# A change to a kernel

A Trainium2 kernel in raw Bass. Each change is traced through the code before it is run; then its result is given, and at the end why.

## The inputs

From the reference program:

~~~python
D_MODEL = 1024
BATCH = 1
SEQ = 512
DEPTH = 1
CTX_LEN = 256
GRID_W = 64
EPS = 1e-6
NEG_INF = -1e30
GDN_HEADS = 4
GDN_DK = 128
GDN_DV = 128
GDN_QKV = GDN_HEADS * (2 * GDN_DK + GDN_DV)
GDN_WIDTH = GDN_HEADS * GDN_DV
SHORT_CONV = 5
CHUNK = 64
ATT_HEADS = 8
ATT_KV_HEADS = 2
ATT_GROUP = ATT_HEADS // ATT_KV_HEADS
ATT_HD = 64
ATT_WIDTH = ATT_HEADS * ATT_HD
ATT_KV_WIDTH = ATT_KV_HEADS * ATT_HD
WINDOW = 128
ATT_BLOCK = 128
ROPE_BASE = 10000.0
AXIS_DIM = ATT_HD // 2
STATE_SIZES = (GDN_QKV, 2 * GDN_HEADS, 2 * GDN_HEADS, ATT_KV_WIDTH, ATT_KV_WIDTH)
REST_SIZES = (GDN_WIDTH, ATT_WIDTH, ATT_WIDTH, D_MODEL, D_MODEL)
N_STATE = GDN_QKV + 4 * GDN_HEADS + 2 * ATT_KV_WIDTH
N_IN = N_STATE + GDN_WIDTH + 2 * ATT_WIDTH + 2 * D_MODEL
DEPTH_2 = 2
PLE_DIM = 256
D_MIX = D_MODEL
MLA_HEADS = 8
MLA_NOPE = 64
MLA_ROPE = 32
MLA_V = 64
Q_LORA = 256
KV_LORA = 128
DIL_HEADS = 8
DIL_HEAD_DIM = 64
DIL_CONFIGS = ((128, 1), (512, 4), (2048, 16))
D_FF = 2816
NEG = -1e30
def setup_inputs(seed=0):
    out = dict(first_inputs(seed))
    for name, value in second_inputs(seed + 1).items():
        if name != "x":
            out[name + "_2"] = value
    return out
def setup_inputs(seed=0):
    import zlib
    import numpy as np
    out = dict(_drawn_inputs(seed))
    spreads = {}
    factors = {'ctx': 2.717,
     'norm_w': 8.0,
     'b_mod': 5.661,
     'a_log': 2.91,
     'gdn_norm_w': 26.702,
     'q_norm_w': 8.0,
     'k_norm_w': 8.0,
     'sink': 8.0,
     'q_norm_2': 58.76,
     'kv_norm_2': 29.912,
     'group_out_norm_2': 26.24,
     'norm_gains_2': 5.724}
    for name, (base, spread) in spreads.items():
        noise = np.random.default_rng([zlib.crc32(name.encode()), seed]).standard_normal(out[name].shape)
        drawn = base * np.exp(spread * noise) if base else spread * noise
        out[name] = jnp.asarray(drawn.astype(out[name].dtype))
    for name, factor in factors.items():
        out[name] = (out[name] * factor).astype(out[name].dtype)
    return out
~~~

## The kernel

This version passes the check below. Parts that the changes do not touch are left out, as marked.

~~~python
import itertools
import math
from contextlib import ExitStack, contextmanager
import concourse.bass as bass
import numpy as np
from concourse import mybir
F32 = mybir.dt.float32
F32R = mybir.dt.float32r
I32 = mybir.dt.int32
ALU = mybir.AluOpType
ACT = mybir.ActivationFunctionType
AX = mybir.AxisListType.X
P = 128
D = 1024
KD = D // P
SEQ = 512
# ... lines 17 to 33 left out
HD = 64
GK = 8
RAW = 4
# ... lines 37 to 39 left out
    at = 0
# ... lines 41 to 56 left out
        self.sem, self.base = sem, base
    def __call__(self, n):
        return self.sem, self.base + n
class Room:
    UNIT = SEQ * 4
    def __init__(self, kit, unit):
        self.kit, self.at = kit, kit.space + unit * self.UNIT
    def __call__(self, name, shape, dtype=F32):
        self.kit.placed += 1
        tensor = self.kit.nc.alloc_sbuf_tensor_at(f"{name}_at{self.kit.placed}", shape, dtype, offset=self.at)
        self.at += -(-4 * math.prod(shape[1:]) // 64) * 64
        return tensor
class Kit:
    SEMS = 39
    def __init__(self, nc, ctx, dram):
        self.nc, self.ctx, self.dram = nc, ctx, dram
        self.stage_no = 0
        self.granule = 0
        self.placed = 0
        self.counted = {}
        self.residual = ctx.enter_context(nc.sbuf_tensor("residual", [P, KD, SEQ], F32))
        self.sets = [[ctx.enter_context(nc.semaphore(f"set{s}_{i}")) for i in range(self.SEMS)] for s in range(2)]
        self.w_landed = [ctx.enter_context(nc.semaphore(f"w_landed{i}")) for i in range(RAW)]
        self.w_hi_ready = ctx.enter_context(nc.semaphore("w_hi_ready"))
        self.w_split = ctx.enter_context(nc.semaphore("w_split"))
        self.w_used = ctx.enter_context(nc.semaphore("w_used"))
        sb = lambda n, s, d=F32: ctx.enter_context(nc.sbuf_tensor(n, s, d))
        self.w_raw = sb("w_raw", [P, RAW, GK * P])
        self.small = sb("small", [P, SMALL_W])
        self.squares = sb("squares", [P, len(SQUARES), P])
        self.pairs = [ctx.enter_context(nc.psum_tensor(f"pair{i}", [P, 1024], F32)) for i in range(4)]
# ... lines 88 to 90 left out
        self.table_stored = ctx.enter_context(nc.semaphore("table_stored"))
        self.rope_table = nc.dram_tensor("rope_table", (P, 4, SEQ), F32, kind="Internal").ap()
    def par(self, name, a=0, b=None):
        at, width = SMALL[name]
        return self.small[:, at + a:at + (width if b is None else b)]
    def square(self, name):
# ... lines 97 to 103 stand in the diff
    def take(self, granules):
        self.granule += granules
        return self.granule - granules
    def split_ring(self, slots, sb):
        self.split = slots
        self.w_hi = sb("w_hi", [P, slots, GK, P], F32R)
        self.w_lo = sb("w_lo", [P, slots, GK, P], F32R)
    def w_fetch(self, eng, g):
        if g >= N_GRANULES:
            return
        if g >= RAW:
            eng.wait_ge(self.w_split, g - RAW + 1)
        slot = g % RAW
        eng.dma_start(self.w_raw[:, slot], self.dram["weights"][g]).then_inc(self.w_landed[slot], 16)
    def w_make_hi(self, eng, g):
        if g >= N_GRANULES:
            return
        slot = g % RAW
        eng.wait_ge(self.w_landed[slot], (g - slot) * (16 // RAW) + 16)
        if g >= self.split:
            eng.wait_ge(self.w_used, g - self.split + 1)
        eng.activation(self.w_hi[:, g % self.split].rearrange("p k n -> p (k n)"), self.w_raw[:, slot],
                       ACT.Copy).then_inc(self.w_hi_ready, 1)
    def w_make_lo(self, eng, g):
# ... lines 128 to 130 left out
        eng.tensor_tensor(self.w_lo[:, g % self.split].rearrange("p k n -> p (k n)"), self.w_raw[:, g % RAW],
                          self.w_hi[:, g % self.split].rearrange("p k n -> p (k n)").bitcast(F32),
                          ALU.subtract).then_inc(self.w_split, 1)
    def w_hi_half(self, eng, g, part):
        slot, c = g % RAW, slice(part * GK * P // 2, (part + 1) * GK * P // 2)
        if part == 0:
            eng.wait_ge(self.w_landed[slot], (g - slot) * (16 // RAW) + 16)
# ... lines 138 to 160 left out
def stage(kit):
# ... lines 162 to 165 left out
    with ExitStack() as ctx:
        if n:
            kit.nc.gpsimd.sem_clear(range(other[0].num, other[-1].num + 1))
        st = ctx.enter_context(kit.nc.Block(no_gpsimd_drain=True))
# ... lines 170 to 176 left out
    for _ in range(count):
        pe.matmul(kit.banks[bank][:, 0:HALF], kit.square("ones"), kit.squares[:, 0:2, :].rearrange("p a n -> p (a n)"),
                  start=True, stop=True)
class Normed:
    def __init__(self, kit, sem, buf, src, tiles, gain, rstd, hi, lo, shift=None, offset=None):
        self.buf, self.src, self.tiles, self.gain, self.rstd, self.offset = buf, src, tiles, gain, rstd, offset
        self.hi, self.lo, self.shift = hi, lo, shift
        self.scaled, self.rounded, self.rested = sem("scaled"), sem("rounded"), sem("rested")
    def dve_part(self, dve, first=0, last=None, behind=None):
        last = self.tiles if last is None else last
        def rest(t):
            dve.wait_ge(self.rounded, t + 1)
            if self.shift is None:
                dve.tensor_tensor(self.lo(t), self.buf[:, t % 2], self.hi(t).bitcast(F32),
                                  ALU.subtract).then_inc(self.rested, 1)
            else:
                dve.scalar_tensor_tensor(self.lo(t), self.buf[:, t % 2], self.shift(t), self.hi(t).bitcast(F32), ALU.add,
                                         ALU.subtract).then_inc(self.rested, 1)
        for t in range(first, last):
# ... lines 196 to 200 left out
            elif self.gain(t) is None:
                dve.tensor_tensor(self.buf[:, t % 2], self.src(t), self.rstd(t), ALU.mult).then_inc(self.scaled, 1)
# ... lines 203 to 210 left out
    def act_part(self, act, first=0, last=None):
        last = self.tiles if last is None else last
        for t in range(first, last):
            act.wait_ge(self.scaled, t + 1)
            if self.shift is None:
                act.activation(self.hi(t), self.buf[:, t % 2], ACT.Copy).then_inc(self.rounded, 1)
            else:
                act.activation(self.hi(t), self.buf[:, t % 2], ACT.Identity, bias=self.shift(t)).then_inc(self.rounded, 1)
def cols(half):
    return slice(half * HALF, (half + 1) * HALF)
class Entry:
# ... lines 222 to 227 left out
        self.kit, self.g0, self.gain, self.delta_gain, self.leave = kit, g0, gain, delta_gain, leave
        self.partial = kit.exit_work[:, 0]
        self.hi, self.lo = kit.h
# ... lines 231 to 238 left out
    def dve_tiles(self, dve, makes, inverse_at):
        kit, x = self.kit, self.kit.residual
# ... lines 241 to 250 left out
        def rest(n):
            c, t = cols(n // KD), n % KD
            dve.wait_ge(*self.rounded(n + 1))
            dve.scalar_tensor_tensor(self.lo[:, t, c], x[:, t, c], self.gain(t), self.hi[:, t, c].bitcast(F32), ALU.mult,
                                     ALU.subtract).then_inc(self.h_ready.sem, 1)
# ... lines 256 to 268 left out
    def act_round(self, act, half, t):
# ... lines 270 to 272 left out
        act.activation(self.hi[:, t, c], x[:, t, c], ACT.Copy, scale=self.gain(t)).then_inc(self.rounded.sem, 1)
# ... lines 274 to 278 left out
    def act_partial(self, act, half):
        act.wait_ge(*self.summed(2 * half + 2))
        act.activation(self.partial[:, cols(half)], self.kit.banks[self.SUM_BANK[half]][:, 0:HALF],
                       ACT.Copy).then_inc(self.part_copied.sem, 1)
# ... lines 283 to 290 left out
        half, second = divmod(batch, 2)
# ... lines 292 to 301 left out
        kit, (half, t) = self.kit, divmod(n, KD)
# ... lines 303 to 329 left out
        kit, leave = self.kit, self.leave
# ... lines 331 to 340 left out
        for half in range(2):
# ... lines 342 to 361 left out
        kit, leave = self.kit, self.leave
# ... lines 363 to 373 left out
class Exit:
# ... lines 375 to 377 left out
        self.kit, self.factor, self.ends, self.full = kit, factor, ends, KD - len(ends)
# ... lines 379 to 388 left out
    def act_squares(self, act, half):
        for t, src, ready in self.ends:
            act.wait_ge(*self.out_added(t - 2))
            act.wait_ge(*ready(half))
            act.activation(self.sq[:, t % 2, cols(half)], src(half), ACT.Square).then_inc(self.out_squared.sem, 1)
# ... lines 394 to 422 left out
        for i, (t, _, _) in enumerate(self.ends):
# ... lines 424 to 427 left out
    at = (layer * NORMS + norm) * KD
# ... lines 429 to 431 left out
        self.kit, self.delta_gain, self.leave = kit, delta_gain, leave
# ... lines 433 to 436 left out
        for half in range(2):
# ... lines 438 to 446 left out
        for half in range(2):
# ... lines 448 to 455 left out
        kit, x = self.kit, self.kit.residual
        for half in range(2):
# ... lines 458 to 522 left out
        self.kit, self.pos_int, self.pos, self.ang, self.turns, self.half = kit, pos_int, pos, ang, turns, half
# ... lines 524 to 536 left out
        kit, step, n = self.kit, self.step, 0
# ... lines 538 to 575 left out
def spread_columns(kit, pe, columns, blocks, bank=1):
# ... lines 577 to 582 left out
        self.kit, self.src, self.width, self.blocks, self.bank = kit, src, width, width // P, bank
# ... lines 584 to 621 left out
class Modulation:
    def __init__(self, kit, sem, name, g0, parts, bank, rows, turned_pair):
        self.kit, self.g0, self.parts, self.bank, self.rows, self.pair = kit, g0, parts, bank, rows, turned_pair
# ... lines 625 to 627 left out
        kit, g = self.kit, self.g0 + n
# ... lines 629 to 646 left out
    def dve_biased(self, dve, mod, first):
        dve.wait_ge(self.turned, 1)
        bias = self.kit.par("b_mod").rearrange("p (a k) -> p a k", a=3)
        for j in range(self.parts):
            src = self.pair[:, 2 * j * P:2 * (j + 1) * P].rearrange("p (c q w) -> p q c w", c=2, q=4)[:, :, :, 0:2]
# ... lines 652 to 655 left out
def opening(kit, ctx_in, rstd_x, rstd_ctx, rstd_columns, spare, scaled_x):
    g0 = kit.take(16)
    q, k, v, qb, zb = spare
    with ExitStack() as ctx:
        sb = lambda n, s, d=F32: ctx.enter_context(kit.nc.sbuf_tensor(n, s, d))
# ... lines 661 to 667 left out
            of_ctx = Scales(kit, sem, "ctx", ctx_in, CTX, v[:, 0, 0:CTX], (v[:, 1, 0:CTX], v[:, 2, 0:CTX]), roots[:, 1],
                            ctx_columns, rstd_ctx, 6)
# ... lines 670 to 748 left out
def project_state(kit, h_x, h_ctx, q, k, v, plain, normed, spare):
# ... lines 750 to 753 left out
    with ExitStack() as ctx:
        with stage(kit) as (block, sem):
            drained, cleared = sem("drained"), sem("cleared")
# ... lines 757 to 839 left out
            def _(dve):
                def body(t):
# ... lines 842 to 848 left out
                    src, dst = padded[:, t % 2], conv[:, t % 2, 0:width]
# ... lines 850 to 863 left out
def heads_and_gates(kit, h, raw, tokens, heads, tables, loads, gate_cols, g):
# ... lines 865 to 882 left out
    with ExitStack() as ctx:
        sb = lambda n, s: ctx.enter_context(kit.nc.sbuf_tensor("hg_" + n, s, F32))
# ... lines 885 to 889 left out
        with stage(kit) as (block, sem):
            selected = sem("selected")
            drained, turned, side_read, k_copied = sem("drained"), sem("turned"), sem("side_read"), sem("k_copied")
            squared, summed, rooted, inverted = sem("squared"), sem("summed"), sem("rooted"), sem("inverted")
            spread, scaled, cleared, loaded = sem("spread"), sem("scaled"), sem("cleared"), sem("loaded")
            cos_done, sin_done, rotated = sem("cos_done"), sem("sin_done"), sem("rotated")
# ... lines 896 to 1123 left out
            def _(dve):
# ... lines 1125 to 1136 left out
                def scale(i):
                    src, _, gain = items[i]
# ... lines 1139 to 1233 left out
def window_attention(kit, items, o_tok, times, dst):
# ... lines 1235 to 1239 left out
    with ExitStack() as ctx:
        sb = lambda m, s: ctx.enter_context(kit.nc.sbuf_tensor("window_" + m, s, F32))
# ... lines 1242 to 1244 left out
        with stage(kit) as (block, sem):
            scored, masked, peaked, sunk = sem("scored"), sem("masked"), sem("peaked"), sem("sunk")
# ... lines 1247 to 1366 left out
def delta_inverse(kit, q, k, gate_cols, levels, inverse, attend, q_dec):
    beta, big_g = gate_cols[0], gate_cols[1]
    nc = kit.nc
    H, STEPS = 64, LEVELS - 1
    with ExitStack() as ctx:
        sb = lambda n, s: ctx.enter_context(nc.sbuf_tensor("inv_" + n, s, F32))
        low, near, x_mat = sb("low", [P, 2, 512]), sb("near", [P, 2, 512]), sb("x", [P, 2, 4 * H])
# ... lines 1374 to 1385 left out
        with stage(kit) as (block, sem):
# ... lines 1387 to 1399 left out
            def _(pe):
# ... lines 1401 to 1413 left out
                def k_products(c, d, first=0, behind=HEADS):
                    other, ready = ((k, kk_ready), (q, kq_ready))[d]
# ... lines 1416 to 1418 left out
                    tok = slice(c * P, (c + 1) * P)
# ... lines 1420 to 1488 left out
            def _(dve):
# ... lines 1490 to 1496 left out
                def strengths(c, d):
# ... lines 1498 to 1502 left out
                    raw, faded = heads(raw_bank(c, 0)), heads(near[:, d])
# ... lines 1504 to 1648 left out
def delta_scan(kit, k, k_tok, v_tok, gate_cols, inverse, attend, q_dec, o):
    beta, _, _, beta_exp_g, exp_rest, exp_last = gate_cols
    order = ((4, 5, 0, 1, 2, 3), (5, 4, 3, 2, 1, 0))
    with ExitStack() as ctx:
        sb = lambda n, s: ctx.enter_context(kit.nc.sbuf_tensor("scan_" + n, s, F32))
# ... lines 1654 to 1659 left out
        with stage(kit) as (block, sem):
# ... lines 1661 to 1730 left out
            def _(dve):
                for s in range(NCH):
                    for d in range(2):
# ... lines 1734 to 1744 left out
                        dve.tensor_tensor(r_mat[:, d], v_beta[:, d], r_mat[:, d], ALU.subtract).then_inc(r_ready[d], 1)
# ... lines 1746 to 1766 left out
            def _(act):
                for s in range(NCH):
                    for d in range(2):
# ... lines 1770 to 1774 left out
                        act.activation(v_new[:, d], bank[2 + d][:, :], ACT.Copy).then_inc(v_ready[d], 1)
                    for d in range(2):
                        c = order[d][s]
                        if 2 <= s < ALONE:
                            act.wait_ge(out_summed[d], s - 1)
                            act.activation(q_dec[:, d, c], bank[6 + d][:, :], ACT.Copy).then_inc(out_ready, 1)
def closing(kit, o, yb, rstd_columns):
# ... lines 1782 to 1786 left out
    with ExitStack() as ctx:
        sb = lambda n, s, d=F32: ctx.enter_context(kit.nc.sbuf_tensor(n, s, d))
# ... lines 1789 to 1795 left out
        with stage(kit) as (block, sem):
            drained, spread = sem("drained"), sem("spread")
# ... lines 1798 to 1810 left out
            def _(pe):
# ... lines 1812 to 1835 left out
                for t in range(3, GATES):
                    if t >= RING:
                        pe.wait_ge(drained, t - RING + 1)
# ... lines 1839 to 1847 left out
                for u in range(KD):
                    if u == 0:
                        pe.wait_ge(rooted, HEADS)
                    elif u < 4:
                        pe.wait_ge(drained, 14 + 2 * u)
# ... lines 1853 to 1855 left out
                    for which, (hi, lo, ready) in enumerate(((ya_hi, ya_lo, a_rested), (yb_hi, yb_lo, b_rested))):
                        for k in range(4):
                            if u == 0:
                                pe.wait_ge(ready, k + 1)
# ... lines 1860 to 1874 left out
            def _(act):
# ... lines 1876 to 1881 left out
                for t in range(GATES):
# ... lines 1883 to 1896 left out
                    drain.then_inc(drained, 1)
                    if 5 <= t < 9:
                        act.activation(yb_hi[:, t - 5], yb[:, t - 5], ACT.Copy).then_inc(b_rounded, 1)
                    if 10 <= t < 18 and t % 2 == 0:
                        i = (t - 10) // 2
                        act.wait_ge(a_ready, i + 1)
                        act.activation(ya_hi[:, i], gated[:, i % 2], ACT.Copy).then_inc(a_rounded, 1)
                for u in range(KD):
                    kit.w_make_hi(act, g1 + u + 4)
                    act.wait_ge(y_ready, u + 1)
                    act.activation(y_hi[:, u], y[:, u % 2], ACT.Copy).then_inc(y_rounded, 1)
# ... lines 1908 to 1910 left out
            def _(dve):
# ... lines 1912 to 1917 left out
                def merge(u):
                    bank_a, bank_b = merge_banks(u)
                    dve.wait_ge(kit.w_used, g1 + u + 1)
                    dve.wait_ge(drained, 13 + u)
# ... lines 1922 to 1931 left out
                    dve.tensor_tensor(y_lo[:, u], y[:, u % 2], y_hi[:, u].bitcast(F32), ALU.subtract).then_inc(y_rested, 1)
# ... lines 1933 to 1935 left out
                for t in range(GATES):
# ... lines 1937 to 1939 left out
                    if 6 <= t < 10:
                        i = t - 6
                        dve.wait_ge(b_rounded, i + 1)
                        dve.tensor_tensor(yb_lo[:, i], yb[:, i], yb_hi[:, i].bitcast(F32), ALU.subtract).then_inc(b_rested, 1)
                    if 9 <= t < 17 and t % 2 == 1:
                        i = (t - 9) // 2
                        dve.wait_ge(scaled, i + 1)
                        dve.wait_ge(drained, i + 1)
# ... lines 1948 to 1950 left out
                    if 11 <= t < 19 and t % 2 == 1:
                        i = (t - 11) // 2
                        dve.wait_ge(a_rounded, i + 1)
                        dve.tensor_tensor(ya_lo[:, i], gated[:, i % 2], ya_hi[:, i].bitcast(F32),
                                          ALU.subtract).then_inc(a_rested, 1)
# ... lines 1956 to 1966 left out
def first_block(kit):
    nc = kit.nc
    dram = kit.dram
    with ExitStack() as outer:
# ... lines 1971 to 1974 left out
        with ExitStack() as state:
            sb = lambda n, s, d=F32: state.enter_context(nc.sbuf_tensor(n, s, d))
# ... lines 1977 to 1981 left out
            with ExitStack() as attn:
# ... lines 1983 to 2014 left out
                with ExitStack() as heads_ctx:
                    o_tok = heads_ctx.enter_context(nc.sbuf_tensor("o_tok", [P, 4, 512], F32))
                    items = []
                    for h in range(8):
                        lane = slice(HD * (h // 4), HD * (h // 4) + HD)
# ... lines 2020 to 2040 left out
def normed_h(kit, sem, buf, src, width, who, rstd, h_hi, h_lo, at):
    return Normed(kit, sem, buf, lambda t: src[:, t], KD, lambda t: kit.gain[:, t, who:who + 1], lambda t: rstd[:, 0:width],
                  lambda t: h_hi[:, t, at:at + width], lambda t: h_lo[:, t, at:at + width],
                  lambda t: kit.shift[:, t, who:who + 1])
class Ffn:
# ... lines 2046 to 2049 left out
        self.kit, self.g0 = kit, kit.take(self.GRANULES)
# ... lines 2051 to 2069 left out
        kit, (hi, lo) = self.kit, self.kit.h
# ... lines 2071 to 2100 left out
        for half in range(2):
# ... lines 2102 to 2112 left out
    def act(self, act):
        kit, g0, g1 = self.kit, self.g0, self.g1
        a_hi, _ = kit.a
        def round_up(f):
            act.wait_ge(*self.a_ready(f + 1))
            act.activation(a_hi[:, f], self.a[:, f % 2], ACT.Copy).then_inc(self.a_rounded.sem, 1)
# ... lines 2119 to 2139 left out
    def dve(self, dve):
        kit, g0, g1 = self.kit, self.g0, self.g1
        a_hi, a_lo = kit.a
        def rest(f):
            dve.wait_ge(*self.a_rounded(f + 1))
            dve.tensor_tensor(a_lo[:, f], self.a[:, f % 2], a_hi[:, f].bitcast(F32),
                              ALU.subtract).then_inc(self.a_rested.sem, 1)
# ... lines 2147 to 2172 left out
        for t in range(KD - 1):
# ... lines 2174 to 2176 left out
            dve.tensor_copy(kit.delta[:, t], kit.banks[self.DOWN_BANKS[t % 4]][:, :]).then_inc(self.out_stored.sem, 1)
        kit.w_make_lo(dve, g1 + 3 * KD)
class Mixer:
    TILES, UPS, ITEMS = 12, 14, 64
    RING = (0, 1, 7, 3, 2, 0, 1, 6, 7, 3, 2, 0)
    UP_RING = (3, 7, 2, 6)
    ROPES, UP_ENDS = 11, (5, 9, 13)
    HI_IN_ITEMS, LO_IN_ITEMS = range(33, 41), range(35, 43)
    SQUARES_AT = {24: (0, 3), 28: (0, 0), 39: (0, 2), 41: (0, 1), 54: (1, 3), 58: (1, 0)}
    ROOT_AT = 42
# ... lines 2187 to 2192 stand in the diff
        self.entry = Entry(kit, self.g0, gains(kit, layer, 2), delta_gain, leave)
        mark = kit.mark
        self.loaded, self.ones_set = mark("loaded", 32), mark("ones_set", 2)
        self.drained, self.columns_turned, self.columns_ready = mark("in_drained", 12), mark("columns_turned", 1), mark("columns_ready", 1)
        self.lat_squared, self.lat_summed, self.lat_rooted, self.lat_inverted = (
            mark("lat_squared", 3), mark("lat_summed", 2), mark("lat_rooted", 2), mark("lat_inverted", 2))
        self.lat_scaled, self.lat_rounded, self.lat_rested = mark("lat_scaled", 3), mark("lat_rounded", 3), mark("lat_rested", 3)
# ... lines 2200 to 2206 stand in the diff
            mark(n, self.ITEMS) for n in ("scored", "masked", "exped", "turned", "copied", "weighed", "item_inverted", "stored"))
        self.m_squared, self.m_rooted, self.m_inverted, self.m_scaled, self.m_turned, self.m_rounded, self.m_rested = (
            mark(n, c) for n, c in (("m_squared", 8), ("m_rooted", 2), ("m_inverted", 2), ("m_scaled", 8), ("m_turned", 8),
                                    ("m_rounded", 8), ("m_rested", 8)))
        self.full = KD - 2
        self.out_stored, self.half_done = mark("out_stored", self.full), mark("half_done", 2)
        self.exit = Exit(kit, 1, [(t, lambda half, t=t: self.last_half(t, half), lambda half, t=t: (
            kit.w_used, self.o0 + t + 1) if half else self.half_done(2)) for t in (KD - 2, KD - 1)])
        self.exit.source = lambda t, half: self.last_half(t, half) if t >= self.full else kit.delta[:, t, cols(half)]
        self.exit.makes, self.exit.third_at = 2, -1
        order = [(h, n) for pair in ((3, 0), (2, 1)) for h in range(8) for n in pair]
        self.items = [(kind, h, n) for kind in range(2) for h, n in order]
# ... lines 2219 to 2226 left out
    def up_ready(self, j):
        if j in self.UP_ENDS:
            return self.kit.w_used, self.u0 + self.UP_ENDS.index(j) + 1
        return self.up_done(j + 1 - sum(e < j for e in self.UP_ENDS))
    def rope_job(self, r):
        b = self.b
        if r == 0:
# ... lines 2234 to 2240 stand in the diff
        t = 0 if r == 5 else r - 7
        return b["kd"][:, t], [(slice(0, P), b["kd"][:, t])], 32, 1, self.drained(t + 9)
    def swap(self, sp, r):
        src, _, rows, _, ready = self.rope_job(r)
        sp.wait_ge(*ready)
        if r >= 2:
            sp.wait_ge(*self.rope_added(r - 1))
        out = self.b["by_sin"][:, r % 2]
        for at in range(*(HD, HD + 32, rows) if r == 0 else (0, P, rows)):
            there = at ^ rows
# ... lines 2251 to 2256 stand in the diff
        kind, h, n = self.items[i]
# ... lines 2258 to 2264 stand in the diff
        sp.wait_ge(kit.table_stored, 16)
# ... lines 2266 to 2271 stand in the diff
                self.swap(sp, t - 3)
            if g == self.o0:
                for r in (8, 9, 10):
                    self.swap(sp, r)
    def pool(self, pool):
        kit, b = self.kit, self.b
        pool.wait_ge(*self.leave.out_summed(2))
        for v in (b["vd"], b["vm"]):
            pool.memset(v[:, :, :, HD:HD + 1], 1.0).then_inc(self.ones_set.sem, 1)
        pool.wait_ge(*self.loaded(32))
        for r in range(self.ROPES):
            src, _, _, table, ready = self.rope_job(r)
            pool.wait_ge(*ready)
# ... lines 2285 to 2297 stand in the diff
        g0, u0, v0, o0 = self.g0, self.u0, self.v0, self.o0
        ident = kit.square("ident")
        self.entry.pe(pe)
        for t in range(3, self.TILES):
            if t == 4:
                pe.wait_ge(*self.entry.rooted(2))
            if t >= 5 and t != 7:
                pe.wait_ge(*self.drained(max(i for i in range(t) if self.RING[i] == self.RING[t]) + 1))
# ... lines 2306 to 2327 left out
        for j in range(self.UPS):
            pe.wait_ge(*(self.drained((10, 9, 11, 8)[j]) if j < 4 else self.up_drained(j - 3)))
            if j in (0, 2):
                pe.wait_ge(*self.lat_rested(2 if j == 0 else 3))
            if j in (0, 6, 10):
                pe.wait_ge(kit.w_split, u0 + (0, 6, 10).index(j) + 1)
# ... lines 2334 to 2340 left out
            else:
                tok = slice((j - 6) * P, (j - 5) * P)
                last = matmul3(pe, out, [x[:, 2, tok] for x in lat], kit.w_wide(u0 + 1, 0), True, True)
            last.then_inc(kit.w_used if j in self.UP_ENDS else self.up_done.sem, 1)
            if j in (2, 3):
                src, _, _, _, ready = self.rope_job(j + 4)
                pe.wait_ge(*ready)
                pe.matmul(kit.banks[j + 2][:, :], kit.square("swap_16"), src, start=True, stop=True).then_inc(
                    self.rows_turned.sem, 1)
        def score(i):
            kind, head, _ = self.items[i]
            q, k, _, _, w, _ = self.item(i)
            if i >= 2:
                pe.wait_ge(*self.masked(i - 1 if i < 34 else i - 2))
            if i == 0:
                pe.wait_ge(*self.key_copied(1))
            if i < 16 and i % 4 == 0:
                pe.wait_ge(*self.up_drained(11 + i // 4))
# ... lines 2359 to 2369 stand in the diff
                pe.wait_ge(*self.drained(12))
            if k == 0 and c >= 2:
                pe.wait_ge(*self.vd_drained(c - 1))
            if i < KD and k % 2 == 0:
                pe.wait_ge(kit.w_split, v0 + k // 2 + 1)
            last = matmul3(pe, kit.banks[self.VALUE_BANKS[c % 2]][:, :], [x[:, k, c * P:(c + 1) * P] for x in h], kit.w_wide(v0 + k // 2, k % 2),
# ... lines 2376 to 2403 left out
        def features(m, bank):
            kind, f = divmod(m, 4)
            pe.wait_ge(*self.m_scaled(4 * (kind + 1)))
# ... lines 2407 to 2410 left out
        hi, lo = h
        def first_features(t):
            if t == 0:
                pe.wait_ge(*self.m_rested(4))
            pe.wait_ge(kit.w_split, o0 + t + 1)
# ... lines 2416 to 2446 left out
        for t in (4, 5):
            pe.wait_ge(kit.w_split, o0 + t + 1)
# ... lines 2449 to 2451 left out
        for half in range(2):
            for t in (KD - 2, KD - 1):
                if half == 0:
                    pe.wait_ge(kit.w_split, o0 + t + 1)
# ... lines 2456 to 2463 left out
    def act(self, act):
        kit, b, g0, o0 = self.kit, self.b, self.g0, self.o0
        hi, _ = kit.h
        group = lambda m: kit.par("group_norm", self.layer * KD + m, self.layer * KD + m + 1)
        self.entry.act(act, self.made)
        for t in range(self.TILES):
            if t == 3:
                for i in range(3):
                    act.wait_ge(*self.drained(i + 1))
# ... lines 2473 to 2479 left out
            if t == 8:
                for i in range(3):
                    act.wait_ge(*self.lat_scaled(i + 1))
                    act.activation(b["lat_hi"][:, i], b["lat_buf"][:, i % 2], ACT.Copy).then_inc(self.lat_rounded.sem, 1)
            if t == 9:
                act.wait_ge(*self.rope_added(1))
                act.activation(b["kh"][HD:HD + 32], b["k_rope"][HD:HD + 32, :][:, None, :].to_broadcast([32, 8, SEQ]),
                               ACT.Copy).then_inc(self.key_copied.sem, 1)
# ... lines 2488 to 2491 left out
        for j in range(self.UPS):
# ... lines 2493 to 2502 left out
            else:
                dst, h = (b["kh"], 2 * (j - 2)) if j < 6 else (b["qh"], 2 * (j - 10))
                for i in range(2):
                    last = act.activation(dst[0:HD, h + i], bank[i * HD:(i + 1) * HD, :], ACT.Copy)
# ... lines 2507 to 2514 left out
        def copy(i):
# ... lines 2516 to 2519 left out
            act.activation(b["probs_t"][:, i % 3, 0:w], kit.banks[4 + i % 2][:, 0:w], ACT.Copy).then_inc(self.copied.sem, 1)
        def square(kind, c):
            act.activation(b["group_sq"][:, :], b[("o_lat", "o_dil")[kind]][:, c], ACT.Square,
                           accum_out=b["m_total"][:, 4 * kind + c:4 * kind + c + 1]).then_inc(self.m_squared.sem, 1)
        def root(kind):
            act.wait_ge(*self.m_squared(4 * (kind + 1)))
            act.activation(b["m_root"][:, 4 * kind:4 * kind + 4], b["m_total"][:, 4 * kind:4 * kind + 4], ACT.Sqrt,
                           scale=1.0 / 512, bias=kit.eps[:, 0:1]).then_inc(self.m_rooted.sem, 1)
# ... lines 2528 to 2539 stand in the diff
                kit.w_make_hi(act, self.v0 + 2 + i // 2)
            if i in self.SQUARES_AT:
                kind, c = self.SQUARES_AT[i]
                act.wait_ge(*self.stored(32 * kind + (16 if c in (0, 3) else 32)))
                if done:
                    act.wait_ge(*self.m_squared(done))
                square(kind, c)
                done += 1
            if i == self.ROOT_AT:
                root(0)
            if i - 1 in self.TURN_AT:
                round_m(self.TURN_AT.index(i - 1), 0)
        act.wait_ge(*self.stored(self.ITEMS))
        for c in (2, 1):
            act.wait_ge(*self.m_squared(done))
            square(1, c)
            done += 1
# ... lines 2557 to 2559 left out
        for t in range(self.full):
            kit.w_make_hi(act, o0 + t + 4)
            act.wait_ge(*self.out_stored(t + 1))
            self.exit.act_square(act, t)
    def dve(self, dve):
        kit, b, g0, o0 = self.kit, self.b, self.g0, self.o0
        hi, lo = kit.h
        group = lambda m: kit.par("group_norm", self.layer * KD + m, self.layer * KD + m + 1)
        def rope(r):
            _, parts, _, table, _ = self.rope_job(r)
            dve.wait_ge(*self.swaps_until(r))
            if r == 0:
                dve.wait_ge(*self.loaded(32))
            if r >= 2:
                dve.wait_ge(*self.rope_added(r - 1))
# ... lines 2575 to 2583 left out
            dve.wait_ge(*self.cos_done(r + 1))
            for rows, out in parts:
                last = dve.tensor_tensor(out, by_cos[rows], by_sin[rows], ALU.add)
            last.then_inc(self.rope_added.sem, 1)
        def latents():
            gain = lambda t: (kit.par("q_norm_2", 2 * self.layer + t, 2 * self.layer + t + 1) if t < 2 else
                              kit.par("kv_norm_2", self.layer, self.layer + 1))
            for t in range(4):
# ... lines 2592 to 2596 left out
                if t >= 1:
                    dve.wait_ge(*self.lat_rounded(t))
                    dve.tensor_tensor(b["lat_lo"][:, t - 1], b["lat_buf"][:, (t - 1) % 2], b["lat_hi"][:, t - 1].bitcast(F32),
                                      ALU.subtract).then_inc(self.lat_rested.sem, 1)
        self.entry.dve(dve, self.made)
        for t in range(self.TILES):
# ... lines 2603 to 2622 left out
            dve.tensor_tensor(dst, self.bank(t), kit.rstd[:, :], ALU.mult).then_inc(self.drained.sem, 1)
# ... lines 2624 to 2628 left out
        def mask(i):
            kind, _, n = self.items[i]
            w = (n + 1) * P
            dve.wait_ge(*self.scored(i + 1))
            if i >= 3:
                dve.wait_ge(*self.exped(i - 2))
            dve.tensor_tensor_reduce(b["scores"][:, i % 3, 0:w], self.score_bank(i)[:, 0:w], b["mask"][:, kind, 512 - w:512],
                                     -((HD + 32) ** -0.5, HD ** -0.5)[kind], -NEG, ALU.add, ALU.min,
                                     b["peak"][:, i % 4:i % 4 + 1]).then_inc(self.masked.sem, 1)
        def store(i):
# ... lines 2639 to 2642 left out
            dve.reciprocal(inv, weighed[:, HD:HD + 1]).then_inc(self.inverted.sem, 1)
            dve.wait_ge(*self.inverted(i + 1))
            dve.tensor_scalar(out, weighed[:, 0:HD], inv, None, ALU.mult).then_inc(self.stored.sem, 1)
        def inverse(kind):
            dve.wait_ge(*self.m_rooted(kind + 1))
            dve.reciprocal(b["m_inv"][:, 4 * kind:4 * kind + 4], b["m_root"][:, 4 * kind:4 * kind + 4]).then_inc(
                self.m_inverted.sem, 1)
            dve.wait_ge(*self.m_inverted(kind + 1))
        def scale(kind, c):
            o = b[("o_lat", "o_dil")[kind]][:, c]
            dve.tensor_scalar(o, o, b["m_inv"][:, 4 * kind + c:4 * kind + c + 1], None, ALU.mult).then_inc(self.m_scaled.sem, 1)
        def rest_m(m, bank):
# ... lines 2655 to 2665 stand in the diff
            if i in (1, 3):
                kit.w_make_lo(dve, self.v0 + 2 + i // 2)
            if i in self.LATE_ROPES:
                rope(self.LATE_ROPES[i])
            if i in self.LO_IN_ITEMS:
                kit.w_lo_half(dve, o0 + (i - self.LO_IN_ITEMS[0]) // 2, (i - self.LO_IN_ITEMS[0]) % 2)
# ... lines 2672 to 2678 left out
            if i - 2 in self.TURN_AT:
                rest_m(self.TURN_AT.index(i - 2), 0)
# ... lines 2681 to 2685 left out
        for t in range(self.full):
            dve.wait_ge(kit.w_used, o0 + t + 1)
            dve.tensor_copy(kit.delta[:, t], kit.banks[t][:, :]).then_inc(self.out_stored.sem, 1)
# ... lines 2689 to 2691 left out
        dve.tensor_scalar(b["vd"][:, c, :, 0:HD], self.kit.banks[self.VALUE_BANKS[c % 2]][:, :].rearrange("p (h n) -> p h n", h=8),
                          b["by_token"][:, c:c + 1], None, ALU.mult).then_inc(self.vd_drained.sem, 1)
# ... lines 2694 to 2697 left out
        super().__init__(kit, 1, [(t, lambda half, t=t: kit.delta[:, t, cols(half)], lambda half, t=t: ple.gated(
            t + 1 + 2 * half)) for t in (KD - 2, KD - 1)])
# ... lines 2700 to 2743 left out
class Ple:
    EMB_BANKS = (0, 1, 4, 7)
    BANKS = {0: 0, 1: 1, 2: 7, 3: 3, 4: 0, 5: 1}
    def __init__(self, kit, layer, delta_gain, before, emb, sig):
        self.kit, self.before, self.e0, self.emb, self.sig = kit, before, kit.take(3), emb, sig
        self.g0, self.full = kit.take(KD), KD - 2
        self.entry = Entry(kit, self.g0, gains(kit, layer, 6), delta_gain, before.exit)
        self.emb_done, self.emb_drained = kit.mark("emb_done", KD - 2), kit.mark("emb_drained", KD)
# ... lines 2752 to 2762 left out
        kit, (hi, lo), e0, g0 = self.kit, self.kit.h, self.e0, self.g0
# ... lines 2764 to 2812 left out
        for half in range(2):
# ... lines 2814 to 2827 left out
    def act(self, act):
        kit, e0, g0, entry, leave = self.kit, self.e0, self.g0, self.entry, self.before.exit
        def drain(t):
            act.wait_ge(*{3: (kit.w_used, e0 + 1), KD - 1: (kit.w_used, e0 + 3)}.get(t, self.emb_done(t + (t < 3))))
            act.activation(self.emb[:, t], kit.banks[self.EMB_BANKS[t % 4]][:, :], ACT.Copy).then_inc(self.emb_drained.sem, 1)
# ... lines 2833 to 2883 left out
        kit, c = self.kit, cols(half)
# ... lines 2885 to 2896 left out
    def dve(self, dve):
        kit, e0, g0, entry, leave = self.kit, self.e0, self.g0, self.entry, self.before.exit
# ... lines 2899 to 2901 left out
        def multiply(t):
            dve.wait_ge(*self.sig_ready(t + 1))
            dve.tensor_tensor(kit.delta[:, t], self.emb[:, t], self.sig[:, t % 2], ALU.mult).then_inc(self.gated.sem, 1)
# ... lines 2905 to 2922 left out
DELTA_UNIT, RSTD_UNIT, H_UNIT, RING_UNIT, EXIT_UNIT, WORK_UNIT, ARENA_UNIT = 0, 8, 9, 25, 41, 44, 48
SPACE_UNITS = 92
def layer_buffers(kit):
    kit.delta = Room(kit, DELTA_UNIT)("delta", [P, KD, SEQ])
    kit.rstd = Room(kit, RSTD_UNIT)("rstd", [P, SEQ])
    room = Room(kit, H_UNIT)
    kit.h = room("h_hi", [P, KD, SEQ], F32R), room("h_lo", [P, KD, SEQ], F32R)
    kit.split_ring(4, Room(kit, RING_UNIT))
    kit.exit_work = Room(kit, EXIT_UNIT)("exit_work", [P, 3, SEQ])
    kit.work = Room(kit, WORK_UNIT)("work", [P, 4, SEQ])
    arena = Room(kit, ARENA_UNIT)
    kit.a = arena("a_hi", [P, FT, SEQ], F32R), arena("a_lo", [P, FT, SEQ], F32R)
    b = {}
    def place(unit, *tensors):
        room = Room(kit, unit)
        for name, shape, *dtype in tensors:
            b[name] = room(name, shape, *dtype)
    place(ARENA_UNIT, ("emb", [P, KD, SEQ]), ("sig", [P, 2, SEQ]))
    place(ARENA_UNIT, ("kd", [P, 4, SEQ]), ("mask", [P, 2, 512]), ("qh", [P, 8, SEQ]), ("kh", [P, 8, SEQ]),
          ("cos_sin", [P, 4, SEQ]), ("lat", [P, 3, SEQ]), ("lat_hi", [P, 3, SEQ], F32R), ("lat_lo", [P, 3, SEQ], F32R),
          ("k_rope", [P, SEQ]), ("vd", [P, 4, 8, HD + 1]), ("vm", [P, 4, 8, HD + 1]))
    place(ARENA_UNIT + 6, ("o_dil", [P, 4, 512]), ("lat_buf", [P, 2, SEQ]), ("rstd_lat", [P, 2, SEQ]))
    place(ARENA_UNIT + 26, ("scores", [P, 3, 512]), ("probs", [P, 3, 512]), ("o_lat", [P, 4, 512]))
    place(EXIT_UNIT, ("lat_sq", [P, 3, SEQ]))
    place(EXIT_UNIT, ("q_rope", [P, 2, SEQ]))
# ... lines 2948 to 2953 stand in the diff
        kit = Kit(nc, ctx, dram)
        with ExitStack() as first:
            sb = lambda n, s, d=F32: first.enter_context(nc.sbuf_tensor(n, s, d))
            kit.split_ring(4, sb)
            kit.c_wide = sb("c_wide", [P, KD, 32])
            first_block(kit)
        with ExitStack() as layers:
            kit.space = -(-nc.sbuf_base // 64) * 64
            layers.enter_context(nc.sbuf_tensor("layers_space", [P, SPACE_UNITS * SEQ + 80], F32))
# ... lines 2963 to 2968 stand in the diff
                sublayers.append(Ffn(kit, layer, 0, gains(kit, layer - 1, 7) if leave else None, leave))
                sublayers.append(Mixer(kit, layer, gains(kit, layer, 1), sublayers[-1].exit, b))
                sublayers.append(Ffn(kit, layer, 1, gains(kit, layer, 3), sublayers[-1].exit))
                sublayers.append(Ple(kit, layer, gains(kit, layer, 5), sublayers[-1], b["emb"], b["sig"]))
            sublayers.append(Last(kit, gains(kit, LAYERS - 1, 7), sublayers[-1].exit))
            chain(kit, sublayers)
# ... lines 2975 to 2992 left out
    at = {}
# ... lines 2994 to 2996 left out
        at[name] = w[:, a:a + n]
# ... lines 2998 to 3022 left out
        half = lambda a: blocks_of(np.ascontiguousarray(a).reshape(a.shape[0], -1)).reshape(4, P, P)
# ... lines 3024 to 3040 left out
        at, width = SMALL[name]
# ... lines 3042 to 3066 left out
def shape_constants():
# ... lines 3068 to 3073 left out
    tok, row = np.arange(SEQ), np.arange(P)
# ... lines 3075 to 3111 left out
~~~

## The check

Each version is built for the chip and then run in the instruction-level simulator with its race detector on. The run must end, and the outputs must be finite and agree with the reference within bounds. A version can fail by a data race, a semaphore race, a deadlock, NaN or inf, wrong values, a read of memory that it has not written, or a refusal by the build. The simulator fills memory that was never written with NaN and refuses most reads of bytes that still belong to an earlier tile.

## Change 1, to the kernel above

~~~diff
--- before.py
+++ after.py
@@ -97,7 +97,8 @@
         return self.squares[:, SQUARES.index(name), :]
     def mark(self, name, total):
         if name not in self.counted:
-            self.counted[name] = [self.ctx.enter_context(self.nc.semaphore("of_" + name)), 0]
+            sem = next(self.stage_sems, None)
+            self.counted[name] = [sem if sem is not None else self.ctx.enter_context(self.nc.semaphore("of_" + name)), 0]
         entry = self.counted[name]
         entry[1] += total
         return Mark(entry[0], entry[1] - total)
@@ -2187,6 +2188,7 @@
     TURN_AT = (47, 50, 53, 56)
     LATE_ROPES = {3: 8, 6: 9, 9: 10}
     VALUE_BANKS = (0, 3)
+    STACKS_AT = (12, 15, 18, 21, 24, 27, 30, 35)
     def __init__(self, kit, layer, delta_gain, leave, b):
         self.kit, self.layer, self.b, self.made, self.leave = kit, layer, b, leave.makes, leave
         self.g0, self.u0, self.v0, self.o0 = kit.take(self.TILES), kit.take(3), kit.take(4), kit.take(KD)
@@ -2200,7 +2202,9 @@
         self.swapped = [mark(f"swapped{i}", 16 * n) for i, n in enumerate((18, 16))]
         self.rows_turned = mark("rows_turned", 2)
         self.cos_done, self.sin_done, self.rope_added = (mark(n, self.ROPES) for n in ("cos_done", "sin_done", "rope_added"))
-        self.q_cleared, self.key_copied = mark("q_cleared", 8), mark("key_copied", 1)
+        self.key_copied = mark("key_copied", 1)
+        self.stack_rounded, self.stack_rested = mark("stack_rounded", 8), mark("stack_rested", 8)
+        self.stacked = [mark(f"stacked{i}", 16 * 24) for i in range(2)]
         self.up_done, self.up_drained = mark("up_done", self.UPS - 3), mark("up_drained", self.UPS)
         self.vd_done, self.vd_drained = mark("vd_done", 3), mark("vd_drained", 4)
         self.scored, self.masked, self.exped, self.turned, self.copied, self.weighed, self.inverted, self.stored = (
@@ -2234,7 +2238,7 @@
             return b["k_rope"][:, :], [(slice(HD, HD + 32), b["k_rope"][HD:HD + 32])], 16, 0, self.drained(4)
         if r < 5:
             raw = self.kit.delta[:, 2 * (r - 1)]
-            return raw, [(slice(0, HD), raw[0:HD]), (slice(HD, P), self.kit.delta[HD:P, 2 * (r - 1) + 1])], 32, 1, self.drained(r + 4)
+            return raw, [(slice(0, P), raw)], 32, 1, self.drained(r + 4)
         if r in (6, 7):
             heads = [(slice(32 * i, 32 * i + 32), b["qh"][HD:HD + 32, 4 * (r - 6) + i]) for i in range(4)]
             return b["q_rope"][:, r - 6], heads, None, 0, self.up_drained(r - 5)
@@ -2251,6 +2255,30 @@
             sp.dma_start(out[at:at + rows], src[there:there + rows]).then_inc(self.swapped[r % 2].sem, 16)
     def swaps_until(self, r):
         return self.swapped[r % 2](16 * sum((2, 4, 4, 4, 4, 4, 0, 0, 4, 4, 4)[r % 2:r + 1:2]))
+    def stack_source(self, s):
+        return (self.kit.delta[:, 2 * s], self.rope_added(s + 2)) if s < 4 else (
+            self.b["kd"][:, s - 4], self.rope_added(6 if s == 4 else s + 4))
+    def stack_parts(self, s):
+        return self.b["stack_hi"][s % 2][:, :], self.b["stack_lo"][s % 2][:, :]
+    def stack_done(self, s):
+        return self.stacked[s % 2](16 * sum(4 if j < 4 else 8 for j in range(s % 2, s + 1, 2)))
+    def stack(self, sp, s):
+        lanes = slice(0, HD), slice(HD, P)
+        hi, lo = (x.bitcast(F32) for x in self.stack_parts(s))
+        done = self.stacked[s % 2].sem
+        sp.wait_ge(*self.stack_rested(s + 1))
+        if s < 4:
+            for lane in range(2):
+                out = self.kit.delta[:, 2 * s + lane]
+                sp.dma_start(out[lanes[lane]], hi[lanes[lane]]).then_inc(done, 16)
+                sp.dma_start(out[lanes[1 - lane]], lo[lanes[lane]]).then_inc(done, 16)
+            return
+        if s > 4:
+            sp.wait_ge(*self.scored(32))
+        for lane in range(2):
+            for half in lanes:
+                for part, x in enumerate((hi, lo)):
+                    sp.dma_start(self.b["k_stack"][s - 4][half, 2 * part + lane].bitcast(F32), x[lanes[lane]]).then_inc(done, 16)
     def score_bank(self, i):
         return self.kit.banks[1 + i % 2 if i < 32 else 1 + (i - 32) % 3]
     def item(self, i):
@@ -2258,7 +2286,8 @@
         w, b, tok = (n + 1) * P, self.b, slice(n * P, (n + 1) * P)
         if kind == 0:
             return b["qh"][0:96, h, tok], b["kh"][0:96, h, 0:w], b["vm"], b["o_lat"][:, n, h * HD:(h + 1) * HD], w, h
-        return self.kit.delta[:, h, tok], b["kd"][:, h // 2, 0:w], b["vd"], b["o_dil"][:, n, h * HD:(h + 1) * HD], w, h
+        twice, low = (b["k_stack"][h // 2][:, 2 * part + h % 2, 0:w] for part in range(2))
+        return b["q_stack"][:, h, tok], (twice, low), b["vd"], b["o_dil"][:, n, h * HD:(h + 1) * HD], w, h
     def sp(self, sp):
         kit, b = self.kit, self.b
         sp.wait_ge(*self.leave.out_summed(2))
@@ -2266,6 +2295,9 @@
         sp.dma_start(b["cos_sin"][:, :, :], kit.rope_table).then_inc(self.loaded.sem, 16)
         sp.dma_start(b["mask"][:, :, :], kit.dram["layer_masks"]).then_inc(self.loaded.sem, 16)
         for g in range(self.g0 + RAW, self.o0 + KD + RAW):
+            if g == self.o0 + RAW:
+                for s in range(8):
+                    self.stack(sp, s)
             kit.w_fetch(sp, g)
             t = g - RAW - 3 - self.g0
             if 3 <= t < 9:
@@ -2285,13 +2317,6 @@
             if r >= 2:
                 pool.wait_ge(*self.rope_added(r - 1))
             pool.tensor_tensor(b["by_cos"][:, r % 2], src, b["cos_sin"][:, table], ALU.mult).then_inc(self.cos_done.sem, 1)
-            if 1 <= r < 5:
-                pool.wait_ge(*self.cos_done(r + 1))
-                pool.wait_ge(*self.swaps_until(r))
-                pool.memset(kit.delta[HD:P, 2 * (r - 1)], 0.0).then_inc(self.q_cleared.sem, 1)
-                pool.wait_ge(*self.q_cleared(2 * r - 1))
-                pool.memset(kit.delta[0:HD, 2 * (r - 1) + 1], 0.0).then_inc(self.q_cleared.sem, 1)
-                pool.wait_ge(*self.q_cleared(2 * r))
         self.exit.pool(pool)
     def pe(self, pe):
         kit, b, h = self.kit, self.b, self.kit.h
@@ -2359,11 +2384,18 @@
             if i in (0, 8):
                 pe.wait_ge(*self.rope_added(7 + i // 8))
             if i == 32:
-                pe.wait_ge(*self.q_cleared(8))
                 pe.wait_ge(*self.rope_added(self.ROPES))
+            if i >= 32 and i % 4 == 0 and i < 48:
+                pe.wait_ge(*self.stack_done(4 + (i - 32) // 4))
             if i == 34:
                 pe.wait_ge(*self.vd_drained(4))
-            pe.matmul(self.score_bank(i)[:, 0:w], q, k, start=True, stop=True).then_inc(self.scored.sem, 1)
+            out = self.score_bank(i)[:, 0:w]
+            if kind == 0:
+                pe.matmul(out, q, k, start=True, stop=True).then_inc(self.scored.sem, 1)
+            else:
+                twice, low = k
+                pe.matmul(out, q, twice, start=True, stop=False)
+                pe.matmul(out, q, low, start=False, stop=True).then_inc(self.scored.sem, 1)
         def values(i):
             c, k = divmod(i, KD)
             if i == 0:
@@ -2528,12 +2560,22 @@
         def round_m(m, bank):
             act.wait_ge(*self.m_turned(m + 1))
             act.activation(hi[:, m], kit.banks[bank][:, :], ACT.Copy, scale=group(m)).then_inc(self.m_rounded.sem, 1)
+        def stack_round(s):
+            src, ready = self.stack_source(s)
+            act.wait_ge(*ready)
+            if s < 2:
+                act.wait_ge(*self.rope_added(self.ROPES))
+            else:
+                act.wait_ge(*self.stack_done(s - 2))
+            act.activation(self.stack_parts(s)[0], src, ACT.Copy).then_inc(self.stack_rounded.sem, 1)
         done = 0
         for i in range(self.ITEMS + 2):
             if i >= 2:
                 copy(i - 2)
             if i < self.ITEMS:
                 exp(i)
+            if i in self.STACKS_AT:
+                stack_round(self.STACKS_AT.index(i))
             if i in self.HI_IN_ITEMS:
                 kit.w_hi_half(act, o0 + (i - self.HI_IN_ITEMS[0]) // 2, (i - self.HI_IN_ITEMS[0]) % 2)
             if i in (0, 2):
@@ -2655,11 +2697,18 @@
             dve.wait_ge(*self.m_rounded(m + 1))
             dve.scalar_tensor_tensor(lo[:, m], kit.banks[bank][:, :], group(m), hi[:, m].bitcast(F32), ALU.mult,
                                      ALU.subtract).then_inc(self.m_rested.sem, 1)
+        def stack_rest(s):
+            src, _ = self.stack_source(s)
+            hi, lo = self.stack_parts(s)
+            dve.wait_ge(*self.stack_rounded(s + 1))
+            dve.tensor_tensor(lo, src, hi.bitcast(F32), ALU.subtract).then_inc(self.stack_rested.sem, 1)
         for i in range(self.ITEMS + 5):
             if i < self.ITEMS:
                 mask(i)
             if i >= 5:
                 store(i - 5)
+            if i - 1 in self.STACKS_AT:
+                stack_rest(self.STACKS_AT.index(i - 1))
             if i in (9, 17, 25, 33):
                 dve.wait_ge(*(self.vd_done(i // KD) if i < 33 else (kit.w_used, self.v0 + 4)))
                 self.drain_values(dve, i // KD - 1)
@@ -2948,6 +2997,10 @@
     place(EXIT_UNIT, ("probs_t", [P, 3, 512]))
     place(WORK_UNIT, ("by_cos", [P, 2, SEQ]), ("by_sin", [P, 2, SEQ]))
     place(WORK_UNIT, ("group_sq", [P, 512]))
+    place(DELTA_UNIT, ("q_stack", [P, KD, SEQ], F32R))
+    b["stack_hi"] = [Room(kit, WORK_UNIT + 2 - i)(f"stack_hi{i}", [P, SEQ], F32R) for i in range(2)]
+    b["stack_lo"] = [Room(kit, at)(f"stack_lo{i}", [P, SEQ], F32R) for i, at in enumerate((WORK_UNIT + 3, RSTD_UNIT))]
+    b["k_stack"] = [Room(kit, ARENA_UNIT + at)(f"k_stack{i}", [P, 4, SEQ], F32R) for i, at in enumerate((22, 14, 18, 10))]
     return b
 def program(nc, dram):
     with ExitStack() as ctx:
@@ -2963,6 +3016,7 @@
             b = layer_buffers(kit)
             for name, width in (("peak", 4), ("inv", 4), ("by_token", 4), ("m_total", 8), ("m_root", 8), ("m_inv", 8)):
                 b[name] = layers.enter_context(nc.sbuf_tensor(name, [P, width], F32))
+            kit.stage_sems = iter(kit.sets[kit.stage_no % 2])
             sublayers = []
             for layer in range(LAYERS):
                 leave = sublayers[-1].exit if sublayers else None
~~~

### Trace

1. Hunks in order.
   - `mark`: takes semaphores from `kit.stage_sems` before allocating new ones.
   - `STACKS_AT`: eight item numbers.
   - Marks: `q_cleared` goes; `stack_rounded`, `stack_rested` and two `stacked` come.
   - `rope_job` r 1..4: output is `raw` over all 128 partitions.
   - New `stack*` helpers, with DMAs on SP.
   - `item` kind 1: q from `q_stack`, k as a pair.
   - `sp`: eight stacks before `w_fetch(o0+4)`.
   - `pool`: the clears go.
   - `score`: new waits, two matmuls for kind 1.
   - ACT `stack_round`, DVE `stack_rest`.
   - Placement of `q_stack`, `stack_hi`, `stack_lo`, `k_stack`; `stage_sems` set from `kit.sets`.

2. Algebra. For s < 4, lane 0: `delta[:,2s]` gets hi[0:64] in rows 0:64 and lo[0:64] in rows 64:128. Lane 1: `delta[:,2s+1]` gets hi[64:128] in rows 64:128 and lo[64:128] in rows 0:64. For s >= 4, slot `2*part+lane` gets that lane's hi (part 0) or lo (part 1) in both halves. `item` reads `2*part + h%2` of `k_stack[h//2]`. The first product is (q_hi+q_lo)·k_hi, the second (q_hi+q_lo)·k_lo, so the full product is formed. Head 5 uses `q_stack[:,5]` from s=2 lane 1 and `k_stack[2]` slots 1 and 3, as expected. Every row and column of each tile is written, so the zeros from the old memsets are not needed.

3. Does the in-place rope overwrite `raw` under a reader? Readers are the Pool multiply and the swap DMAs. `rope` has `dve.wait_ge(*self.swaps_until(r))` and `dve.wait_ge(*self.cos_done(r + 1))` before the add. The removed Pool block carried its own waits; Pool's next write of `by_cos[r%2]` keeps `rope_added(r - 1)`. The one wait on `q_cleared` outside Pool, at i == 32, is removed too.

4. Memory map in units (2048 bytes). `by_cos` is 44-45, `by_sin` 46-47, `group_sq` 44. `stack_hi0` = 46, `stack_hi1` = 45, `stack_lo0` = 47, `stack_lo1` = 8 (`rstd`). `group_sq` is untouched by them. The rope buffers are free once all ropes are added: `if s < 2: act.wait_ge(*self.rope_added(self.ROPES))`. For `rstd`, the printed readers are the twelve DVE drains, ahead on the same queue and behind a long chain of waits; value drains use `by_token`. Whoever makes `by_token` is left out, but `columns_ready` belongs to the input phase.

5. Arena offsets: `kd` 0-3, `mask` 4-5, `qh` 6-13, `kh` 14-21, `cos_sin` 22-25, `lat` 26 on. `o_dil` is 6-9, `scores` 26-28, `probs` 29-31, `o_lat` 32-35. `k_stack` 0..3 lie at 22-25, 14-17, 18-21, 10-13. The first covers `cos_sin`, whose readers end at `rope_added(11)`, waited through round 0. The other three cover `kh` and `qh[4:8]`; `if s > 4: sp.wait_ge(*self.scored(32))` follows all 32 kind-0 scores. `k_stack[3]` starts at 10 and `o_dil` ends at 9, so they do not meet. `vd` starts at 36.

6. `delta` as the target for s < 4: `stack_rested(s + 1)` means ACT and DVE have read `delta[:,2s]`. Its rope is done by `rope_added(s + 2)` (s=0 is r=1, second add). Odd tiles no longer have a rope writer. The later `tensor_copy(kit.delta[:, t], ...)` waits `w_used` past o0, which PE raises after its scores; PE matmuls complete in program order by the Trainium skill's page TensorE: Matmul & The Clock Gate.

7. Counts on `stacked`. Even: s=0 64, s=2 128, s=4 256, s=6 384; odd is the same; the mark reserves 16*24 = 384. Can s+2 contribute to a wait for s? DMAs of s+2 need `stack_rested(s+3)`, hence round s+2, which waited `stack_done(s-2)` in its own index, that is stack s. Two stacks of one parity are never in flight together, so only the full sum meets a threshold. That fits the Trainium skill's DMA: Bandwidth & Descriptors warning on shared semaphores.

8. Ring reuse. Round s writes `hi[s%2]` after `stack_done(s-2)`, so both the DMA read and DVE's subtract are over. DVE writes `lo[s%2]` after `stack_rounded(s+1)`, which carries the same wait. Between DVE and SP, `stack_rested` is raised on the subtract itself.

9. Readiness at PE: i=32 waits stack 4 (even stacks 0, 2, 4 done), i=36 stack 5 (1, 3, 5), i=40 stack 6, i=44 stack 7. Items run heads in pairs of n, so 32-35 use heads 0,1: q from s=0, k from s=4. Items 36-39 use heads 2,3: s=1 and s=5. Items 44-47 use heads 6,7: s=3 and s=7. From 48 the heads repeat. All are covered.

10. Could it deadlock? SP reaches the stacks after `w_fetch(o0+3)`, which needs w_split v0+4, made by DVE at i=3. Swaps 8..10 come earlier at g == o0. Round 0 at ACT 12 needs rope 10 from DVE i=9. Round 2 at 18 needs stack 0, rested at DVE 13. Round 4 at 24 needs stack 2, rested at 19. Round 6 at 30 needs stack 4, rested at 25, with no score wait. Round 7 at 35 needs stack 5: rested at 28 and score 31. Score 36 needs stack 5 too, not ACT 35. DVE 36 runs `mask(36)` first, needing score 36, then waits round 7; neither needs stack 7. Score 44 needs stack 7, from DVE 36. With masked(i-2) bounding the lookahead, no cycle appears.

11. SP holds back `w_fetch(o0+4)` until stack 7. Its weights are first needed by `w_make_hi(o0+t+4)` after the items; `HI_IN_ITEMS` touch o0..o0+3, already fetched. That closes.

12. Matmul legality: both operands are F32R, K=128, output at most 512 columns, one bank, `start=True` then `start=False` back to back, with `scored` on the second. Bank 3 is guarded by `vd_drained(4)` at 34. The DMAs use F32 views on both sides, so nothing casts. `q_stack` bytes are written under `delta`'s name with values that ACT and DVE rounded to F32R. Whether the builder follows rounding through a DMA is something the Trainium skill does not say.

13. Borrowed semaphores: is the set clean? Stage n clears `other`. If the last stage was N-1 and `stage_no` is N, the set of parity N was cleared at stage N-1's start, and that is the one taken. The lines picking `other`, and whether `chain` opens a stage that also names semaphores, are left out. If it opens one, it clears the opposite set.

14. Weighing: every printed access is ordered and the arithmetic is complete. The riskiest access is the DMA into `k_stack[1..3]` over `kh` and `qh`, closed by `sp.wait_ge(*self.scored(32))`. Residual doubt lies in semaphore reuse and the F32R view. The forecast is a pass.

Verdict before the run: it passes the check (chance of passing: 77 in 100).

### Result

The version read memory that it had not written, or went out of bounds.

~~~text
RuntimeError: Attempt to read data for sbuf tensor q_stack_at36_8926 (id: 140) accessed memory that's potentially conflicting with
  - delta_at1_8891 (line 66, 
~~~

## Trying a fix

The read is of `q_stack`, placement 36, and the bytes still belong to `delta`, placement 1; 8926 and 8891 only end the two names, id 140 belongs to `q_stack`, and line 66 to the `delta` entry, where the message is cut. `place(DELTA_UNIT, ("q_stack", ...))` lays the new tensor over `delta`, and `item` makes the kind 1 scores read `b["q_stack"]`. Yet `stack` for s < 4 sends its DMAs to `out = self.kit.delta[:, 2 * s + lane]`, so nothing writes through `q_stack`, and the first such score reads bytes owned by `delta`. Step 12 noticed the name but asked only about rounding. The repair must write under the name that is read. Reading `delta` instead would give the matmul F32 operands. `k_stack`, `stack_hi` and `stack_lo` are written and read by their own names.

~~~diff
--- before.py
+++ after.py
@@ -2270,5 +2270,5 @@
         if s < 4:
             for lane in range(2):
-                out = self.kit.delta[:, 2 * s + lane]
+                out = self.b["q_stack"][:, 2 * s + lane].bitcast(F32)
                 sp.dma_start(out[lanes[lane]], hi[lanes[lane]]).then_inc(done, 16)
                 sp.dma_start(out[lanes[1 - lane]], lo[lanes[lane]]).then_inc(done, 16)
~~~

Each of the four stacks fills all 128 rows of two `q_stack` tiles, so every byte read gains the right owner; addresses, counts and waits stay the same. The F32 view matches that of `k_stack`, which the build accepted. `delta` tiles still to be roped or rounded are not taken over, and later sublayers write `delta` before reading it. What remains is a second fault hidden so far, most likely in the borrowed semaphores or the tolerance. Chance of passing: 82 in 100.

The patched version passed the check.

The run confirms that the name was what the check refused, and that no further fault shows there; the patched version was not run on a chip. The patch only quiets the check: the same DMAs put the same bytes at the same addresses behind the same waits, and neither an overlap nor a part of the change is given up. "later sublayers write `delta` before reading it" rests partly on left-out lines and was a guess.

## Why change 1 failed

The rule that decides the case is the check's own: most reads are refused while their bytes "still belong to an earlier tile", this one among them, and the tensor that wrote them last is the one they belong to. Before the change `item` returned `self.kit.delta[:, h, tok]`, and the rope's outputs and the Pool clears went through `kit.delta` too, so writer and reader shared one name.

On a chip the address is what counts, and the bytes were the right ones, ordered by `stack_done`. By the code only the checker objects; a chip run of either version is not run. The repair makes the names agree and alters no value.

The trace in hindsight. Step 12 met the mismatch and asked only whether rounding is followed through a DMA; it took equal addresses for a legal read. Setting `out = self.kit.delta[:, 2 * s + lane]` beside `return b["q_stack"][:, h, tok]` would have shown a read whose name has no printed writer. Step 6 spoke of "`delta` as the target" without asking which name the reader uses, and step 14 ranked `k_stack` riskiest although it is written and read under one name.

Step 7 holds: ACT's round s+2 waits for stack s, so two stacks of one parity are not in flight together. Step 9 holds as well: item 36 takes its q from s=1, which the wait for stack 5 covers. The patched version leaves both as they were.

To carry over. When a change places a second tensor over bytes of another, check for every read that the last write of those bytes went through the same tensor name, since this simulator tracks ownership by tensor and not only by address.
